# A change to a kernel

A Trainium2 kernel in raw Bass for eight cores. Each change is traced through the code before it is run; then its result is given, and at the end why.

## The inputs

From the reference program:

~~~python
D_MODEL = 1024
BATCH = 1
SEQ = 1024
DEPTH = 1
D_MIX = D_MODEL
CONV_WIDTH = D_MIX // 2
CONV_K = 3
ATTN_HEADS = 8
HEAD_DIM = 64
ATTN_WIDTH = ATTN_HEADS * HEAD_DIM
IDX_HEADS = 8
IDX_DIM = 64
TOPK_MAX = 256
Q_BLOCK = 128
GROUP_DIM = 64
N_GROUPS = D_MIX // GROUP_DIM
NORM_EPS = 1e-6
NEG_INF = -1e30
IN_SPLIT_SIZES = (CONV_WIDTH, CONV_WIDTH, CONV_WIDTH, CONV_WIDTH,
                  ATTN_WIDTH, ATTN_WIDTH, ATTN_WIDTH, ATTN_WIDTH,
                  IDX_HEADS * IDX_DIM, IDX_DIM, IDX_HEADS)
IN_COLS = sum(IN_SPLIT_SIZES)
kernel_name = "hybrid_shortconv_dsa_alibi_adaln"
_drawn_inputs = setup_inputs
def setup_inputs(seed: int = 0) -> dict:
    key = jax.random.key(seed)
    ks = jax.random.split(key, 12)
    f32 = jnp.float32
    x = jax.random.normal(ks[0], (BATCH, SEQ, D_MODEL), f32)
    c = jax.random.normal(ks[1], (BATCH, D_MODEL), f32)
    w_ada = jax.random.normal(ks[2], (DEPTH, D_MODEL, 3 * D_MODEL), f32) * (0.5 * D_MODEL ** -0.5)
    b_ada = jax.random.normal(ks[3], (DEPTH, 3 * D_MODEL), f32) * 0.02
    w_in = jax.random.normal(ks[4], (DEPTH, D_MODEL, IN_COLS), f32) * (D_MODEL ** -0.5)
    conv_w = jax.random.normal(ks[5], (DEPTH, CONV_K, CONV_WIDTH), f32) * (CONV_K ** -0.5)
    conv_b = jax.random.normal(ks[6], (DEPTH, CONV_WIDTH), f32) * 0.02
    idx_k_gain = 1.0 + 0.02 * jax.random.normal(ks[7], (DEPTH, IDX_DIM), f32)
    idx_k_bias = 0.02 * jax.random.normal(ks[8], (DEPTH, IDX_DIM), f32)
    mix_norm_gain = 1.0 + 0.02 * jax.random.normal(ks[9], (DEPTH, D_MIX), f32)
    w_out = jax.random.normal(ks[10], (DEPTH, D_MIX, D_MODEL), f32) * (D_MIX ** -0.5)
    final_gain = 1.0 + 0.02 * jax.random.normal(ks[11], (D_MODEL,), f32)
    return {"x": x, "c": c, "w_ada": w_ada, "b_ada": b_ada, "w_in": w_in,
            "conv_w": conv_w, "conv_b": conv_b, "idx_k_gain": idx_k_gain,
            "idx_k_bias": idx_k_bias, "mix_norm_gain": mix_norm_gain,
            "w_out": w_out, "final_gain": final_gain}
def setup_inputs(seed=0):
    import zlib
    import numpy as np
    out = dict(_drawn_inputs(seed))
    spreads = {}
    factors = {'conv_b': 8.0,
     'idx_k_gain': 4.777,
     'idx_k_bias': 5.523,
     'mix_norm_gain': 8.0,
     'final_gain': 2.824}
    for name, (base, spread) in spreads.items():
        noise = np.random.default_rng([zlib.crc32(name.encode()), seed]).standard_normal(out[name].shape)
        drawn = base * np.exp(spread * noise) if base else spread * noise
        out[name] = __import__('jax').numpy.asarray(drawn.astype(out[name].dtype))
    for name, factor in factors.items():
        out[name] = (out[name] * factor).astype(out[name].dtype)
    return out
~~~

## The kernel

This version passes the check below. Parts that the changes do not touch are left out, as marked.

~~~python
from contextlib import ExitStack
import concourse.bass as bass
from concourse import mybir
CORES = 8
P = 128
S = 1024
DM = 1024
KT = DM // P
NT = S // P
HALF = 512
HD = 64
HEADS = 8
PAIRS = HEADS // 2
GROUPS = HALF // HD
CT = HALF // P
# ... lines 16 to 24 left out
CW = P + HALO
COL = {"cb": 0, "cc": 512, "cx": 1024, "cz": 1536, "q": 2048, "k": 2560, "v": 3072, "az": 3584, "qi": 4096}
COL_KI = 4608
KIW = HD + HEADS
V_C, V_SCALE, V_SHIFT, V_CW, V_CB, V_GAIN, V_KG, V_KB, V_OWN, V_END = 0, 8, 16, 24, 36, 40, 48, 49, 50, 52
# ... lines 30 to 34 left out
ACT = mybir.ActivationFunctionType
# ... lines 36 to 47 stand in the diff
    with ExitStack() as ctx:
# ... lines 49 to 52 left out
        def sem(name):
            return ctx.enter_context(nc.semaphore(name))
        def region(*spec):
# ... lines 56 to 63 stand in the diff
        k_raw, k_sq, z_k, ki_s, qi2, qi_raw, _, over_first = region(
            ("k_raw", [P, S], F32), ("k_sq", [P, NT, HD], F32), ("z_k", [P, NT, HD], F32), ("ki_s", [P, S], F32R),
            ("qi2", [P, PAIRS, 2, 2, P], F32R), ("qi_raw", [P, S], F32), ("before_over", [P, S], F32),
# ... lines 67 to 75 left out
        _, wki_cat, wki_raw, wi_cat, centre, centre_gain = region(
            ("before_wki", [P, 6 * S], F32), ("wki_cat", [P, KT, P], F32R), ("wki_raw", [P, KT, KIW], F32),
            ("wi_cat", [P, KT, 2 * HEADS], F32R), ("centre", [P, 2, HD], F32), ("centre_gain", [P, P], F32))
        _, k2_raw, k2_hi = region(("before_k2", [P, 4 * S], F32), ("k2_raw", [P, SLAB], F32), ("k2_hi", [P, SLAB], F32R))
        _, k2_lo = region(("before_k2_lo", [P, 4 * S], F32), ("k2_lo", [P, SLAB], F32R))
        k_s = sb("k_s", [P, HEADS, S], F32R)
        (ring_raw,) = region(("ring_raw", [P, SLOTS, SLAB], F32))
        ring_lo = sb("ring_lo", [P, SLOTS, SLAB], F32R)
        ring_hi = sb("ring_hi", [P, SLOTS, SLAB], F32R)
        (h_raw,) = region(("h_raw", [P, KT, 2, CW], F32))
        h_own = sb("h_own", [P, KT, 2, CW], F32R)
# ... lines 87 to 90 left out
        (silu_row,) = region(("silu_row", [P, S], F32))
        z_gate = sb("z_gate", [P, 2, HALF], F32)
        ident = sb("ident", [P, P], F32)
        ones = sb("ones", [P, 1], F32)
        vec = sb("vec", [P, V_END], F32)
# ... lines 96 to 99 left out
        silu_c = sb("silu_c", [P, 3, KT], F32)
        half_gain = sb("half_gain", [P, KT], F32)
# ... lines 102 to 127 left out
        y_sq, y_c, o_raw, tap_out = row(late_a, 0), row(late_a, 4), row(late_a, 5), late_a[:, 3, HALF:HALF + P]
        b_v2, b_v = row(late_a, 3), late_a[:, 5, HALF:S]
        conv_in = late_b[:, 0:2, 0:4 * CW].rearrange("p t (a c n) -> p t a c n", a=2, c=2)
        final_gain, x_own, gate_part, gate_all = (rows2(late_b, r) for r in (0, 2, 4, 6))
        result, scaled, fin_sq = rows2(late_a, 0), rows2(late_a, 2), rows2(late_a, 4)
        ps_l = ps("ps_l", [P, 2, S])
        ps_p = ps("ps_p", [P, 2, HALF])
        ps_m = ps("ps_m", [P, 2, HALF])
        vec_in = sem("vec_in")
        x_loaded = [sem(f"x_loaded{i}") for i in range(KT)]
        ki_in = sem("ki_in")
# ... lines 139 to 142 left out
        late_in = sem("late_in")
        stored = [sem("stored0"), sem("stored1")]
        const_step = sem("const_step")
# ... lines 146 to 150 left out
        silu_spread = sem("silu_spread")
# ... lines 152 to 157 left out
        mod_made = sem("mod_made")
# ... lines 159 to 163 left out
        w_low = sem("w_low")
        w_used = sem("w_used")
# ... lines 166 to 169 left out
        centre_scaled = sem("centre_scaled")
        centre_turned = sem("centre_turned")
        centre_done = sem("centre_done")
# ... lines 173 to 176 left out
        ki_z = sem("ki_z")
        ki_turned = sem("ki_turned")
# ... lines 179 to 183 left out
        k_low = sem("k_low")
        qi_copied = sem("qi_copied")
# ... lines 186 to 200 left out
        gate_added = sem("gate_added")
# ... lines 202 to 209 left out
        u_made = sem("u_made")
# ... lines 211 to 216 left out
        selected = sem("selected")
# ... lines 218 to 225 left out
        var_done = sem("var_done")
# ... lines 227 to 234 stand in the diff
        fin_base = sem("fin_base")
# ... lines 236 to 238 left out
        silu_saved = sem("silu_saved")
        own_scaled = sem("own_scaled")
# ... lines 241 to 247 stand in the diff
        own_low = sem("own_low")
# ... lines 249 to 260 left out
        def loaded(name):
            if name in APART:
                return apart_in[APART.index(name)], 16
            i = PLACE[name]
            return w_loaded[i % SLOTS], 16 * (i // SLOTS + 1)
        def part(ring, name, **shape):
            form = "p (k n) -> p k n" if shape else None
            if name == "k2":
# ... lines 269 to 278 stand in the diff
        def in_halves(t):
            return t.rearrange("p (h n) -> p h n", h=2)
# ... lines 281 to 290 left out
        def cols(half):
            return slice(half * HALF, (half + 1) * HALF)
        def bank_of_v(t):
            return ps_m[:, t, :] if t < 2 else ps_l[:, (t - 2) % 4 // 2, cols(t % 2)]
        def doubled(t):
            return t.rearrange("p (g c n) -> p g c n", c=2, n=HD)
# ... lines 297 to 300 left out
        def groups(t):
            return t.rearrange("p (g n) -> p g n", n=HD)
# ... lines 303 to 306 left out
        def _(sp):
            sp.dma_start(vec[:], vecs).then_inc(vec_in, 16)
            def load_x(kt):
                sp.dma_start(x_in[:, kt, :], xt[:, kt, :]).then_inc(x_loaded[kt], 16)
            def load(name):
                i = PLACE[name]
                if i >= SLOTS:
                    before = STREAM[i - SLOTS]
                    if before in SPLIT:
                        sp.wait_ge(w_used, USED[before] + 1)
                    else:
                        sp.wait_ge(gate_added, int(before[1:]) + 1)
                sp.dma_start(ring_raw[:, i % SLOTS, :], stream[i]).then_inc(w_loaded[i % SLOTS], 16)
            def load_ada(a, kt):
# ... lines 321 to 341 stand in the diff
                sp.dma_start(wv_raw[:, 2 * i:2 * i + 2, :], w_v[:, 2 * i:2 * i + 2, :]).then_inc(v_in[i], 16)
            for name in STREAM[PLACE["k3"] + 1:]:
# ... lines 344 to 360 stand in the diff
            for h in range(2):
                sp.wait_ge(stored[h], 16)
        @block.gpsimd
        def _(pool):
            G = nc.gpsimd
# ... lines 366 to 383 left out
            def slab_low(name):
                pool.wait_ge(w_high, SPLIT[name] + 1)
                G.tensor_tensor(part(ring_lo, name), part(ring_raw, name), part(ring_hi, name).bitcast(F32),
                                ALU.subtract).then_inc(w_low, 1)
# ... lines 388 to 401 left out
            link(G.tensor_scalar(score[:], score[:], own[:, 0:1], NEG, ALU.is_lt, ALU.mult))
            G.affine_select(out=score[:, OWN:S], in_=score[:, OWN:S], compare_op=ALU.is_ge, fill=NEG, base=0,
                            pattern=[[-1, P]], channel_multiplier=1).then_inc(const_done, 1)
# ... lines 405 to 410 stand in the diff
                two = slice(2 * i, 2 * i + 2)
                G.tensor_tensor(wv_lo[:, two, :], wv_raw[:, two, :], wv_hi[:, two, :].bitcast(F32),
                                ALU.subtract).then_inc(wv_low, 1)
# ... lines 414 to 417 left out
            pool.wait_ge(v_mm, NT // 2)
            G.memset(gate_part, 0.0).then_inc(gate_cleared, 1)
            G.iota(neg_dist, pattern=[[HALF, 2], [1, HALF]], base=-OWN, channel_multiplier=-1,
                   allow_small_or_imprecise_dtypes=True).then_inc(dist_made, 1)
# ... lines 422 to 428 stand in the diff
                G.tensor_tensor(gate_part, gate_part, part(ring_raw, f"g{k}", k=2, n=HALF), ALU.add).then_inc(gate_added, 1)
# ... lines 430 to 460 left out
            slab_low("cc3")
            slab_low("cx3")
            conv_taps(1)
# ... lines 464 to 471 stand in the diff
            act.wait_ge(vec_in, 16)
            A.activation(silu_c[:, 0, :], vec[:, V_C:V_C + KT], ACT.Tanh, scale=0.5).then_inc(silu_tanh, 1)
            def square(kt):
                act.wait_ge(x_loaded[kt], 16)
                if kt >= 4:
                    act.wait_ge(x_summed, kt - 3)
                A.activation(sq[:, sq_slot(kt), :], x_in[:, kt, :], ACT.Square).then_inc(x_sq, 1)
            def scaled_high(kt):
                act.wait_ge(mod_made, kt + 1)
                A.activation(h_hi[:, kt, :], x_in[:, kt, :], ACT.Copy, scale=mod[:, 0, kt:kt + 1]).then_inc(h_high, 1)
            def slab_high(name):
                act.wait_ge(*loaded(name))
# ... lines 484 to 506 stand in the diff
            A.activation(root[:, 0, :], ps_m[:, 0, 0:NT], ACT.Sqrt, scale=1.0 / DM, bias=eps[:, 0:1]).then_inc(r_root, 1)
            act.wait_ge(r_spread, 1)
            A.activation(in_halves(r_all[:]), ps_m[:], ACT.Copy).then_inc(r_copied, 1)
# ... lines 510 to 513 left out
            def own_shifted(kt):
                if kt == 0:
                    act.wait_ge(own_scaled, 1)
                act.wait_ge(mod_made, KT + kt + 1)
                A.activation(h_raw[:, kt, 0, :], h_raw[:, kt, 0, :], ACT.Identity, scale=mod[:, 0, kt:kt + 1],
                             bias=mod[:, 1, kt:kt + 1]).then_inc(own_made, 1)
            def turned_high(dst, src, turned, done):
                for half in range(2):
                    act.wait_ge(turned, half + 1)
                    A.activation(dst[:, 2 * half:2 * half + 2, :, 0, :], two_pairs(src, half), ACT.Copy).then_inc(done, 1)
            def values_weight_high(i):
                act.wait_ge(v_in[i], 16)
# ... lines 526 to 549 stand in the diff
            act.wait_ge(ki_var, 1)
            A.activation(root_k[:, 0, :], kvar[:], ACT.Sqrt, scale=1.0 / HD, bias=eps[:, 0:1]).then_inc(ki_root, 1)
            keys_high(0)
            slab_high("k3")
            values_weight_high(0)
            values_weight_high(1)
            act.wait_ge(ki_turned, 1)
            for half in range(2):
                A.activation(ki_s[0:HD, cols(half)], ps_l[0:HD, 0, cols(half)], ACT.Identity,
                             bias=vec[0:HD, V_KB:V_KB + 1]).then_inc(ki_high, 1)
            act.wait_ge(w_used, USED["qi3"] + 1)
            A.activation(doubled(qi_raw[:]), groups(ps_p[:, 0, :]).unsqueeze(2).to_broadcast([P, HEADS, 2, HD]),
                         ACT.Copy).then_inc(qi_copied, 1)
            values_weight_high(2)
            turned_high(qi2, ps_p, qi_turned, qi_high)
            for i in range(HEADS):
                act.wait_ge(scored, i + 1)
                A.activation(bank_of_score(i), bank_of_score(i), ACT.Relu).then_inc(relu_done, 1)
# ... lines 568 to 576 left out
            def value_high(t):
                act.wait_ge(v_mm, t + 1)
                if t == 0:
                    act.wait_ge(rel_added, HEADS)
                A.activation(v_s[:, t, :, 0:HD], groups(bank_of_v(t)), ACT.Copy, scale=root[:, 1, t:t + 1]).then_inc(v_high, 1)
# ... lines 582 to 584 left out
            def gate_slab(k):
                act.wait_ge(*loaded(f"g{k}"))
                A.activation(part(ring_raw, f"g{k}"), part(ring_raw, f"g{k}"), ACT.Copy,
                             scale=silu_c[:, 2, k:k + 1]).then_inc(gate_scaled, 1)
# ... lines 589 to 604 left out
            slab_high("q1")
            slab_high("q2")
            act.wait_ge(w_used, USED["cb3"] + 1)
# ... lines 608 to 617 stand in the diff
            act.wait_ge(bv_summed, 1)
            A.activation(b_v2[0:2, :], ps_p[0:2, 0, :], ACT.Copy).then_inc(bv_taken, 1)
            slab_high("cx1")
# ... lines 621 to 640 left out
            def turned_p_high(h):
                for half in range(2):
                    act.wait_ge(p_turned, 2 * h + half + 1)
# ... lines 644 to 654 stand in the diff
                    last = A.activation(rs[:, 0, 1, h:h + 1], var[:, 1, h:h + 1], ACT.Sqrt, scale=1.0 / HD,
                                        bias=tiny[:, h:h + 1])
                last.then_inc(rs_root, 1)
            def conv_started(t):
                act.wait_ge(u_made, t + 1)
                A.activation(conv_t[:, t * P:(t + 1) * P], u[:, t * CW + 2:t * CW + 2 + P], ACT.Identity,
                             scale=vec[:, V_CW + 2 * CT + t:V_CW + 2 * CT + t + 1],
                             bias=vec[:, V_CB + t:V_CB + t + 1]).then_inc(conv_first, 1)
            for h in range(HEADS):
# ... lines 664 to 666 left out
                if h == 0:
                    slab_high("cc3")
                    slab_high("cx3")
                if h < 2:
# ... lines 671 to 698 stand in the diff
            act.wait_ge(fin_base, 1)
            act.wait_ge(fin_squared, 2)
            A.activation(fin[:, 3:4], fin[:, 1:2], ACT.Sqrt, scale=1.0 / DM, bias=fin[:, 2:3]).then_inc(fin_root, 1)
        @block.vector
        def _(dve):
# ... lines 704 to 715 left out
            def modulate(a, kt, silu):
                dve.wait_ge(ada_in[kt], 16 * (a + 1))
                V.tensor_tensor_reduce(ada[:, kt, :], ada[:, kt, :], silu, 1.0,
                                       vec[:, (V_SCALE, V_SHIFT)[a] + kt:(V_SCALE, V_SHIFT)[a] + kt + 1],
                                       ALU.mult, ALU.add, mod[:, a, kt:kt + 1]).then_inc(mod_made, 1)
            def sum_square(kt):
                dve.wait_ge(x_sq, kt + 1)
                if kt > 1:
                    dve.wait_ge(x_summed, kt - 1)
                V.tensor_tensor(sq[:, 0, :], sq[:, 0, :], sq[:, sq_slot(kt), :], ALU.add).then_inc(x_summed, 1)
            def scaled_low(kt):
                dve.wait_ge(h_high, kt + 1)
# ... lines 728 to 748 stand in the diff
            def keys_low(c):
# ... lines 750 to 753 left out
            def turned_low(dst, src, high, done):
                for half in range(2):
                    dve.wait_ge(high, half + 1)
                    two = slice(2 * half, 2 * half + 2)
                    V.tensor_tensor(dst[:, two, :, 1, :], two_pairs(src, half), dst[:, two, :, 0, :].bitcast(F32),
# ... lines 759 to 788 stand in the diff
            dve.wait_ge(ki_root, 1)
            link(V.reciprocal(root_k[:, 1, :], root_k[:, 0, :]))
            V.tensor_tensor(z_k[:], ki_parts(1), root_k[:, 1, :].unsqueeze(2).to_broadcast([P, NT, HD]),
# ... lines 792 to 822 left out
            def queries_scaled():
                dve.wait_ge(w_used, USED["q3"] + 1)
                for half in range(2):
                    four = slice(4 * half, 4 * half + 4)
                    V.tensor_tensor(doubled(q_raw[:, half, :]),
# ... lines 828 to 838 stand in the diff
                link(V.tensor_scalar(junk[:], score[:], cand[:, 0:1].bitcast(F32), 0.0, ALU.is_ge, ALU.add,
# ... lines 840 to 889 left out
            def sum_out(pr):
# ... lines 891 to 903 left out
                for h in (2 * pr, 2 * pr + 1):
                    at = slice(h * HD, (h + 1) * HD)
# ... lines 906 to 908 left out
            def normalise(pr):
                dve.wait_ge(rs_root, pr + 2)
                two = slice(2 * pr, 2 * pr + 2)
                link(V.reciprocal(rs[:, 1, 1, two], rs[:, 0, 1, two]))
                for h in (2 * pr, 2 * pr + 1):
# ... lines 914 to 939 stand in the diff
                    dve.wait_ge(gate_spread, 1)
                    V.tensor_scalar(gate_all, ps_p[:], 1.0, None, ALU.mult).then_inc(gate_copied, 1)
# ... lines 942 to 945 left out
                    conv_norm()
# ... lines 947 to 958 stand in the diff
                dve.wait_ge(out_mm, h + 1)
                link(V.tensor_tensor(result[:, h, :], ps_p[:, h, :], gate_all[:, h, :], ALU.mult))
                V.tensor_tensor(result[:, h, :], result[:, h, :], x_own[:, h, :], ALU.add).then_inc(out_added, 1)
# ... lines 962 to 972 left out
        def _(pe):
            T = nc.tensor
            pe.wait_ge(const_step, 2)
            pe.wait_ge(silu_done, 1)
            for t in range(KT):
# ... lines 978 to 989 stand in the diff
# ... lines 990 to 996 left out
            def first_keys(c, kt):
                if kt == 0:
                    pe.wait_ge(w_low, SPLIT[f"k{c}"] + 1)
                    if c == 1:
                        pe.wait_ge(centre_done, 1)
                for half in range(2):
# ... lines 1003 to 1027 stand in the diff
                    last.then_inc(x_mm, 1)
            def keys_half(c, half, first=0, last=KT):
                for kt in range(first, last):
                    ins = keys(c, kt, half)
                if half == 1 and last == KT:
                    ins.then_inc(w_used, 1)
            def project_slab(group, i, dst):
                name = f"{group}{i}"
                pe.wait_ge(w_low, SPLIT[name] + 1)
                hi, lo = (part(r, name, k=2, n=HALF) for r in (ring_hi, ring_lo))
                for j in range(2):
                    kt = 2 * i + j
                    T.matmul(dst, own_tok(kt, 1), hi[:, j, :], start=(kt == 0), stop=False)
                    T.matmul(dst, own_tok(kt, 1), lo[:, j, :], start=False, stop=False)
                    last = T.matmul(dst, own_tok(kt, 0), hi[:, j, :], start=False, stop=(kt == KT - 1))
                last.then_inc(w_used, 1)
# ... lines 1044 to 1046 left out
            def turn(dst, src, n=4):
                for t in range(n):
                    last = T.transpose(dst[:, t * P:(t + 1) * P], src[:, t * P:(t + 1) * P], ident[:])
                return last
            def turn_heads(bank, src, half, done):
# ... lines 1052 to 1082 stand in the diff
                dst = ps_p[:, 1, 0:2 * HEADS]
# ... lines 1084 to 1095 stand in the diff
                    pe.wait_ge(k_low, 6)
                elif t == 2:
                    pe.wait_ge(rel_added, HEADS)
# ... lines 1099 to 1103 left out
                for i in range(3 * KT):
                    kt, (h, w) = i // 3, ((h_hi, wv_hi), (h_hi, wv_lo), (h_lo, wv_hi))[i % 3]
                    ins = T.matmul(dst, h[:, kt, tok], w[:, kt, :], start=(i == 0), stop=(i == 3 * KT - 1))
# ... lines 1107 to 1186 left out
            def weigh(h):
# ... lines 1188 to 1194 left out
                for kt in range(NT):
                    if kt % 4 == 0:
                        pe.wait_ge(pt_low, 2 * h + kt // 4 + 1)
                    for half in range(2):
                        last = T.matmul(dst, pt[:, h % 2, half, kt * P:(kt + 1) * P], v_s[:, kt, h, :],
# ... lines 1200 to 1217 stand in the diff
                    logits(h + 2)
# ... lines 1219 to 1230 left out
                if h == 4:
                    pe.wait_ge(gate_copied, 1)
                    pe.wait_ge(conv_tap, 2 * CT)
                    turn(ps_p[:, 1, :], conv_t).then_inc(conv_turned, 1)
                if h == 7:
                    pe.wait_ge(y_made, 1)
                    turn(ps_p[:, 0, :], y_c).then_inc(y_turned, 1)
            weigh(HEADS - 1)
            pe.wait_ge(y_made, 1 + 4)
            turn(ps_l[:, 1, 0:HALF], y_a, 2).then_inc(y_turned, 1)
            project_out(0)
            project_out(1)
            pe.wait_ge(y_made, 1 + 6)
# ... lines 1244 to 1252 stand in the diff
                project_out(KT - 1, [half])
def kernel(x, c, w_ada, b_ada, w_in, conv_w, conv_b, idx_k_gain, idx_k_bias, mix_norm_gain, w_out, final_gain):
# ... lines 1255 to 1261 left out
    x2, w, wa, wo = np.asarray(x)[0], tiles(np.asarray(w_in)[0]), tiles(np.asarray(w_ada)[0]), np.asarray(w_out)[0]
# ... lines 1263 to 1299 left out
    ins = {n: nc.dram_tensor(n, a.shape, F32, kind="ExternalInput").ap() for n, a in maps[0].items()}
# ... lines 1301 to 1305 left out
~~~

## The check

Each version is built for the chip and then run in the instruction-level simulator with its race detector on. The run must end, and the outputs must be finite and agree with the reference within bounds. A version can fail by a data race, a semaphore race, a deadlock, NaN or inf, wrong values, a read of memory that it has not written, or a refusal by the build. The simulator fills memory that was never written with NaN and refuses most reads of bytes that still belong to an earlier tile. The race detector takes semaphore waits and drains, with what follows from them, as order. Queue order serves between TensorE's matmuls and transposes, except in the row-tile case below; on another engine it does not order a compute instruction's write after an earlier compute instruction's read, whatever the distance. It also counts as data races, when nothing orders them, two engines on one PSUM bank and 32-partition quadrant, reads included; two matmuls from different row tiles of one tiling mode into one bank and quadrant; and two Pool instructions in which different Q7 cores both read or both write the same 16 partitions, the cores being counted from each operand's start partition. A wait on an engine's compute instruction covers its earlier compute instructions. Most reads of SBUF or PSUM bytes last written under another tensor's name are refused, padding included.

## Change 1, to the kernel above

~~~diff
--- before.py
+++ after.py
@@ -36,12 +36,11 @@
 SLAB = 1024
 SLOTS = 5
 STREAM = (["k0", "k1"] + [f"qi{i}" for i in range(4)] + ["k3"]
-          + [f"{n}{i}" for n in ("az", "cz", "cb", "q", "g") for i in range(4)]
-          + [n for t in range(CT) for n in (f"cc{t}", f"cx{t}")]
-          + [f"g{i}" for i in range(4, KT)] + [f"wo{i}" for i in (0, 1, 2, 3, 4, 7)])
-APART = ["wo5", "wo6"]
+          + [f"{n}{i}" for n in ("az", "cz", "cb", "q") for i in range(4)] + [f"g{i}" for i in range(KT)]
+          + [n for t in range(CT) for n in (f"cc{t}", f"cx{t}")] + [f"wo{i}" for i in range(3)])
+APART = [f"wo{i}" for i in range(3, KT)]
 PLACE = {n: i for i, n in enumerate(STREAM + APART)}
-SPLIT = {n: i for i, n in enumerate([n for n in STREAM if n[0] not in "gw"] + [f"wo{i}" for i in range(KT)])}
+SPLIT = {n: i for i, n in enumerate(n for n in STREAM if n[0] not in "gw")}
 USED = {n: i for i, n in enumerate(["k0", "k1"] + [f"qi{i}" for i in range(4)] + ["k2"] + list(SPLIT)[6:])}
 TAKEN = {1: 0, 0: 1, 2: 2, 3: 3}
 def build(nc, xt, xo, vecs, w_ki, w_ada, w_v, w_k2, stream, gate_bias, fgain_in, out):
@@ -56,8 +55,7 @@
             with ExitStack() as st:
                 return [sb(name, shape, dt, st) for name, shape, dt in spec]
         late_b, late_a = region(("late_b", [P, KT, S], F32), ("late_a", [P, KT, S], F32))
-        _, yt_hi, yt_lo = region(("before_yt", [P, (2 * KT - 2) * S], F32), ("yt_hi", [P, KT, P], F32R),
-                                 ("yt_lo", [P, KT, P], F32R))
+        _, yt = region(("before_yt", [P, (2 * KT - 2) * S], F32), ("yt", [P, KT, P], F32))
         h_both = sb("h_both", [P, 2, KT, S], F32R)
         h_lo, h_hi = h_both[:, 0], h_both[:, 1]
         (x_in,) = region(("x_in", [P, KT, S], F32))
@@ -227,8 +225,7 @@
         rs_root = sem("rs_root")
         y_made = sem("y_made")
         y_turned = sem("y_turned")
-        y_high = sem("y_high")
-        y_low = sem("y_low")
+        y_ready = sem("y_ready")
         out_mm = sem("out_mm")
         out_added = sem("out_added")
         fin_squared = sem("fin_squared")
@@ -241,7 +238,7 @@
         k2_high = sem("k2_high")
         silu_moved = sem("silu_moved")
         k2_low = sem("k2_low")
-        apart_in = [sem("apart_in0"), sem("apart_in1")]
+        apart_in = [sem(f"apart_in{i}") for i in range(len(APART))]
         u_clear = sem("u_clear")
         own_made = sem("own_made")
         own_high = sem("own_high")
@@ -269,10 +266,9 @@
                 slab = (k2_raw if ring is ring_raw else k2_hi if ring is ring_hi else k2_lo)[:]
             elif name in APART:
                 at = APART.index(name)
-                if ring is ring_hi:
-                    return (h_lo[:, 4:6, HALF:S], h_hi[:, 0:2, HALF:S])[at]
-                r = (2, 6)[at]
-                return (late_b if ring is ring_raw else h_lo)[:, r:r + 2, HALF:S]
+                if at == 4:
+                    return late_a[:, KT - 1, :].rearrange("p (k n) -> p k n", k=2)
+                return (late_b[:, 2:4, HALF:S], late_b[:, 4:6, HALF:S], late_b[:, 6:8, HALF:S], late_a[:, 0:2, HALF:S])[at]
             else:
                 slab = ring[:, PLACE[name] % SLOTS, :]
             return slab.rearrange(form, **shape) if form else slab
@@ -321,21 +317,37 @@
                 if a == 1:
                     sp.wait_ge(mod_made, kt + 1)
                 sp.dma_start(ada[:, kt, :], w_ada[a, kt]).then_inc(ada_in[kt], 16)
+            sp.dma_start(wki_raw[:].rearrange("p k n -> p (k n)"), w_ki).then_inc(ki_in, 16)
+            load_ada(0, 0)
             load_x(0)
-            load_ada(0, 0)
-            sp.dma_start(wki_raw[:].rearrange("p k n -> p (k n)"), w_ki).then_inc(ki_in, 16)
             load("k0")
+            load_ada(0, 1)
             load_x(1)
-            load_ada(0, 1)
             load("k1")
-            for kt in range(2, KT):
-                load_x(kt)
-                load_ada(0, kt)
+            load_ada(0, 2)
+            load_x(2)
+            load_ada(0, 3)
+            load_x(3)
+            load_ada(0, 4)
+            load_ada(0, 5)
+            load_x(4)
+            load_ada(0, 6)
+            load_x(5)
+            load_ada(0, 7)
+            load_x(6)
+            load_x(7)
             sp.dma_start(k2_raw[:], w_k2).then_inc(k2_in, 16)
-            for kt in range(KT):
+            for kt in range(3):
                 load_ada(1, kt)
-            for i in range(4):
-                load(f"qi{i}")
+            load("qi0")
+            load_ada(1, 3)
+            load("qi1")
+            load_ada(1, 4)
+            load_ada(1, 5)
+            load("qi2")
+            load_ada(1, 6)
+            load_ada(1, 7)
+            load("qi3")
             load("k3")
             for i in range(4):
                 sp.wait_ge(mod_made, KT + i + 1)
@@ -344,17 +356,17 @@
                 if name == "g0":
                     sp.wait_ge(gate_cleared, 1)
                     sp.dma_start(gate_part[0:1], gate_bias.rearrange("(a h n) -> a h n", a=1, h=2)).then_inc(bias_in, 16)
-                if name == "cx2":
+                if name == "wo0":
                     sp.wait_ge(v_mm, NT)
+                    sp.wait_ge(selected, 1)
                     for at, apart in enumerate(APART):
                         sp.dma_start(part(ring_raw, apart), stream[PLACE[apart]].rearrange("p (k n) -> p k n", k=2)
                                      ).then_inc(apart_in[at], 16)
-                if name == "wo7":
-                    sp.wait_ge(u_made, CT)
-                    sp.dma_start(x_own, xo.rearrange("p (h n) -> p h n", h=2)).then_inc(late_in, 16)
-                    sp.dma_start(final_gain, fgain_in.rearrange("(a h n) -> a h n", a=1, h=2).to_broadcast([P, 2, HALF])
-                                 ).then_inc(late_in, 16)
                 load(name)
+            sp.wait_ge(u_made, CT)
+            sp.dma_start(x_own, xo.rearrange("p (h n) -> p h n", h=2)).then_inc(late_in, 16)
+            sp.dma_start(final_gain, fgain_in.rearrange("(a h n) -> a h n", a=1, h=2).to_broadcast([P, 2, HALF])
+                         ).then_inc(late_in, 16)
             for h in range(2):
                 sp.wait_ge(out_done, h + 1)
                 sp.dma_start(out[:, h * HALF:(h + 1) * HALF], scaled[:, h, :]).then_inc(stored[h], 16)
@@ -405,6 +417,8 @@
             pool.wait_ge(mod_made, KT + 4)
             for i in range(4):
                 slab_low(f"qi{i}")
+            pool.wait_ge(k2_high, 1)
+            G.tensor_tensor(k2_lo[:], k2_raw[:], k2_hi[:].bitcast(F32), ALU.subtract).then_inc(k2_low, 1)
             slab_low("k3")
             for i in range(4):
                 pool.wait_ge(wv_high, i + 1)
@@ -422,7 +436,7 @@
             for i in range(4):
                 slab_low(f"q{i}")
             pool.wait_ge(bias_in, 16)
-            for k in range(KT // 2):
+            for k in range(KT):
                 pool.wait_ge(gate_scaled, k + 1)
                 if k > 0:
                     pool.wait_ge(gate_added, k)
@@ -464,8 +478,6 @@
             for t in range(2, CT):
                 conv_product(t)
                 conv_taps(t)
-            for i in range(KT):
-                slab_low(f"wo{i}")
         @block.scalar
         def _(act):
             A = nc.scalar
@@ -484,23 +496,25 @@
                 A.activation(part(ring_hi, name), part(ring_raw, name), ACT.Copy).then_inc(w_high, 1)
             act.wait_ge(const_step, 1)
             A.activation(tiny[:, 0:1], eps[:], ACT.Sqrt)
-            square(0)
-            act.wait_ge(silu_spread, 1)
-            A.activation(in_halves(silu_row[:]), ps_m[:], ACT.Copy).then_inc(silu_saved, 1)
-            scaled_high(0)
             act.wait_ge(ki_in, 16)
             A.activation(wki_cat[:, :, 0:HD], wki_raw[:, :, 0:HD], ACT.Copy).then_inc(ki_w_high, 1)
             A.activation(wi_cat[:, :, 0:HEADS], wki_raw[:, :, HD:KIW], ACT.Copy).then_inc(ki_w_high, 1)
+            act.wait_ge(silu_spread, 1)
+            A.activation(in_halves(silu_row[:]), ps_m[:], ACT.Copy).then_inc(silu_saved, 1)
+            act.wait_ge(x_loaded[0], 16)
+            scaled_high(0)
             slab_high("k0")
+            square(0)
             square(1)
             scaled_high(1)
             slab_high("k1")
-            for kt in range(2, KT):
+            for kt in range(2, KT - 2):
                 square(kt)
-                if kt < 6:
-                    scaled_high(kt)
-            scaled_high(6)
-            scaled_high(7)
+                scaled_high(kt)
+            square(KT - 2)
+            square(KT - 1)
+            scaled_high(KT - 2)
+            scaled_high(KT - 1)
             act.wait_ge(k2_in, 16)
             A.activation(k2_hi[:], k2_raw[:], ACT.Copy).then_inc(k2_high, 1)
             act.wait_ge(x_mm, 1)
@@ -526,24 +540,27 @@
                 act.wait_ge(mod_made, KT + 4 + i + 1)
                 two = slice(2 * i, 2 * i + 2)
                 A.activation(wv_hi[:, two, :], wv_raw[:, two, :], ACT.Copy).then_inc(wv_high, 1)
-            for kt in range(3):
+            def own_halves_high(a):
+                act.wait_ge(own_made, 4 * a + 4)
+                four = slice(4 * a, 4 * a + 4)
+                A.activation(h_own[:, four, 1, :], h_raw[:, four, 0, :], ACT.Copy).then_inc(own_high, 1)
+            for kt in range(4):
                 own_shifted(kt)
             act.wait_ge(k_raw_made, 1)
             A.activation(ps_l[:, 0, :], silu_row[:], ACT.Copy).then_inc(silu_moved, 1)
-            own_shifted(3)
             slab_high("qi0")
+            own_halves_high(0)
             keys_high(1)
             slab_high("qi1")
             own_shifted(4)
             own_shifted(5)
+            slab_high("qi2")
             own_shifted(6)
             own_shifted(7)
-            act.wait_ge(own_made, KT)
-            A.activation(h_own[:, :, 1, :], h_raw[:, :, 0, :], ACT.Copy).then_inc(own_high, 1)
+            own_halves_high(1)
             A.activation(shift2[:, :, 0], mod[:, 1, :], ACT.Copy).then_inc(shift_high, 1)
             act.wait_ge(ki_bias, 1)
             A.activation(k_raw[0:HD, :], k_raw[0:HD, :], ACT.Identity, bias=b_ki[0:HD, 0:1]).then_inc(ki_copied, 1)
-            slab_high("qi2")
             act.wait_ge(ki_tok, 1)
             A.activation(k_sq[:], ki_parts(0), ACT.Square).then_inc(ki_sq, 1)
             slab_high("qi3")
@@ -608,10 +625,12 @@
             A.activation(c_b[:], ps_p[:, 0, :], ACT.Copy).then_inc(cb_copied, 1)
             slab_high("q3")
             value_high(4)
-            for k in range(KT // 2):
+            for k in range(KT - 3):
+                gate_slab(k)
+            value_high(5)
+            for k in range(KT - 3, KT):
                 gate_slab(k)
             slab_high("cc0")
-            value_high(5)
             slab_high("cx0")
             slab_high("cc1")
             value_high(6)
@@ -644,11 +663,11 @@
                     if h >= 2:
                         act.wait_ge(pv_done, h - 1)
                     A.activation(pt[:, h % 2, 0, cols(half)], ps_l[:, 1, cols(half)], ACT.Copy).then_inc(pt_high, 1)
-            def mixed_high(n, first, last, bank):
+            def mixed(n, first, last, bank):
                 act.wait_ge(y_turned, n + 1)
                 for kt in range(first, last):
-                    A.activation(yt_hi[:, kt, :], bank[:, (kt - first) * P:(kt - first + 1) * P], ACT.Copy,
-                                 scale=half_gain[:, kt:kt + 1]).then_inc(y_high, 1)
+                    A.activation(yt[:, kt, :], bank[:, (kt - first) * P:(kt - first + 1) * P], ACT.Copy,
+                                 scale=half_gain[:, kt:kt + 1]).then_inc(y_ready, 1)
             def attention_root(pr):
                 act.wait_ge(var_done, 2 * (pr + 1) + (1 if pr >= 2 else 0))
                 for h in (2 * pr, 2 * pr + 1):
@@ -671,28 +690,17 @@
                     conv_copy(h + 2)
                 if h < CT:
                     conv_started(h)
-                if h == 3:
-                    slab_high("wo0")
-                    slab_high("wo1")
-                if h == 4:
-                    slab_high("wo2")
-                    slab_high("wo3")
-                if h == 5:
-                    slab_high("wo4")
-                    slab_high("wo5")
                 if h == 6:
                     act.wait_ge(var_done, 1 + 4)
                     A.activation(rs[:, 0, 0, :], var[:, 0, :], ACT.Sqrt, scale=1.0 / HD, bias=eps[:, 0:1]).then_inc(rs_root, 1)
                     attention_root(0)
                     attention_root(1)
-                    slab_high("wo6")
             attention_root(2)
-            mixed_high(0, 0, CT, ps_p[:, 0, :])
-            mixed_high(1, CT, CT + 2, ps_l[:, 1, 0:HALF])
-            slab_high("wo7")
+            mixed(0, 0, CT, ps_p[:, 0, :])
+            mixed(1, CT, CT + 2, ps_l[:, 1, 0:HALF])
             attention_root(3)
-            mixed_high(2, CT + 2, CT + 3, ps_l[:, 1, HALF:])
-            mixed_high(3, CT + 3, KT, ps_m[:, 0, :])
+            mixed(2, CT + 2, CT + 3, ps_l[:, 1, HALF:])
+            mixed(3, CT + 3, KT, ps_m[:, 0, :])
             for h in range(2):
                 act.wait_ge(out_added, h + 1)
                 A.activation(fin_sq[:, h, :], result[:, h, :], ACT.Square, accum_out=fin[:, h:h + 1]).then_inc(fin_squared, 1)
@@ -728,21 +736,29 @@
                 V.scalar_tensor_tensor(h_lo[:, kt, :], x_in[:, kt, :], mod[:, 0, kt:kt + 1], h_hi[:, kt, :].bitcast(F32),
                                        ALU.mult, ALU.subtract).then_inc(h_low, 1)
             silu_bank = ps_m[:].rearrange("p a n -> p (a n)")
+            dve.wait_ge(const_step, 7)
+            V.tensor_scalar(centre_gain[:], centre_gain[:], vec[:, V_KG:V_KG + 1], None, ALU.mult).then_inc(centre_scaled, 1)
             dve.wait_ge(silu_saved, 1)
             modulate(0, 0, silu_bank)
             scaled_low(0)
-            dve.wait_ge(const_step, 7)
-            V.tensor_scalar(centre_gain[:], centre_gain[:], vec[:, V_KG:V_KG + 1], None, ALU.mult).then_inc(centre_scaled, 1)
-            for kt in range(1, KT):
-                modulate(0, kt, silu_bank if kt < 6 else silu_row[:])
-                if kt < KT - 1:
-                    sum_square(kt)
+            dve.wait_ge(centre_turned, 1)
+            V.tensor_scalar(centre[:, 1, :], ps_p[:, 1, 0:HD], 1.0, None, ALU.mult).then_inc(centre_done, 1)
+            for kt in range(1, 4):
+                modulate(0, kt, silu_bank)
                 scaled_low(kt)
-                if kt == 3:
-                    dve.wait_ge(centre_turned, 1)
-                    V.tensor_scalar(centre[:, 1, :], ps_p[:, 1, 0:HD], 1.0, None, ALU.mult).then_inc(centre_done, 1)
-                if kt == KT - 2:
-                    sum_square(KT - 1)
+                sum_square(kt)
+            modulate(0, 4, silu_bank)
+            modulate(0, 5, silu_bank)
+            scaled_low(4)
+            sum_square(4)
+            modulate(0, 6, silu_bank)
+            scaled_low(5)
+            sum_square(5)
+            modulate(0, 7, silu_bank)
+            sum_square(6)
+            scaled_low(6)
+            sum_square(7)
+            scaled_low(7)
             def keys_scaled(c):
                 dve.wait_ge(w_used, USED[f"k{c}"] + 1)
                 V.tensor_tensor(bank_of_k(c), bank_of_k(c), in_halves(r_all[:]), ALU.mult).then_inc(k_scaled, 1)
@@ -759,30 +775,34 @@
                                     ALU.subtract).then_inc(done, 1)
             def shift(kt, silu=silu_row[:]):
                 modulate(1, kt, silu)
+            def own_halves_low(a):
+                dve.wait_ge(own_high, a + 1)
+                four = slice(4 * a, 4 * a + 4)
+                V.tensor_tensor(h_own[:, four, 0, :], h_raw[:, four, 0, :], h_own[:, four, 1, :].bitcast(F32),
+                                ALU.subtract).then_inc(own_low, 1)
             shift(0)
-            shift(1)
             dve.wait_ge(r_root, 1)
             V.reciprocal(root[:, 1, :], root[:, 0, :]).then_inc(r_inverse, 1)
-            dve.wait_ge(k2_high, 1)
-            V.tensor_tensor(k2_lo[:], k2_raw[:], k2_hi[:].bitcast(F32), ALU.subtract).then_inc(k2_low, 1)
+            shift(1)
             shift(2)
+            shift(3)
             dve.wait_ge(r_copied, 1)
             V.tensor_tensor(h_raw[:, :, 0, :], x_in[:, :, OWN - HALO:S],
                             r_all[:, OWN - HALO:S].unsqueeze(1).to_broadcast([P, KT, CW]), ALU.mult).then_inc(own_scaled, 1)
             dve.wait_ge(ki_mm, 1)
             dve.wait_ge(own_scaled, 1)
             V.tensor_tensor(k_raw[:], ps_l[:, 0, :], r_all[:], ALU.mult).then_inc(k_raw_made, 1)
-            shift(3)
             keys_scaled(1)
             dve.wait_ge(silu_moved, 1)
-            for kt in range(4, KT):
-                shift(kt, ps_l[:, 0, :])
+            shift(4, ps_l[:, 0, :])
+            shift(5, ps_l[:, 0, :])
             keys_low(1)
+            own_halves_low(0)
+            shift(6, ps_l[:, 0, :])
+            shift(7, ps_l[:, 0, :])
             dve.wait_ge(ki_bias_mm, 1)
             V.tensor_scalar(b_ki[0:HD, :], ps_l[0:HD, 0, 0:1], 1.0, None, ALU.mult).then_inc(ki_bias, 1)
-            dve.wait_ge(own_high, 1)
-            V.tensor_tensor(h_own[:, :, 0, :], h_raw[:, :, 0, :], h_own[:, :, 1, :].bitcast(F32),
-                            ALU.subtract).then_inc(own_low, 1)
+            own_halves_low(1)
             keys_scaled(0)
             dve.wait_ge(ki_sq, 1)
             V.tensor_reduce(kvar[:], k_sq[:], axis=mybir.AxisListType.X, op=ALU.add).then_inc(ki_var, 1)
@@ -828,11 +848,6 @@
                                     groups(ps_p[:, 1, :])[:, four, :].unsqueeze(2).to_broadcast([P, 4, 2, HD]),
                                     head_scale[:, four].unsqueeze(2).unsqueeze(3).to_broadcast([P, 4, 2, HD]),
                                     ALU.mult).then_inc(q_scaled, 1)
-            def gate_sum(k):
-                dve.wait_ge(*loaded(f"g{k}"))
-                dve.wait_ge(gate_added, k)
-                V.scalar_tensor_tensor(gate_part, part(ring_raw, f"g{k}", k=2, n=HALF), silu_c[:, 2, k:k + 1], gate_part,
-                                       ALU.mult, ALU.add).then_inc(gate_added, 1)
             link(V.memset(cand[:], 0))
             def bisect(i):
                 junk = over_first if i <= 2 else over
@@ -914,26 +929,14 @@
                     at = slice(h * HD, (h + 1) * HD)
                     V.scalar_tensor_tensor(y_a[:, at], o_raw[:, at], rs[:, 1, 1, h:h + 1], z_gate[:, 0, at], ALU.mult,
                                            ALU.mult).then_inc(y_made, 1)
-            def mixed_low(first, last, bank):
-                dve.wait_ge(y_high, last)
-                for kt in range(first, last):
-                    V.scalar_tensor_tensor(yt_lo[:, kt, :], bank[:, (kt - first) * P:(kt - first + 1) * P],
-                                           half_gain[:, kt:kt + 1], yt_hi[:, kt, :].bitcast(F32), ALU.mult,
-                                           ALU.subtract).then_inc(y_low, 1)
             value_low(7)
             turned_low(q2, ps_m, q_high, q_low)
             mask(0)
             mask(1)
-            gate_sum(4)
             for h in range(HEADS):
                 turned_p_low(h)
                 if h + 2 < HEADS:
                     mask(h + 2)
-                if h == 0:
-                    gate_sum(5)
-                if h == 1:
-                    gate_sum(6)
-                    gate_sum(7)
                 if h in (2, 4):
                     sum_out(h // 2 - 1)
                 if h == 3:
@@ -947,12 +950,8 @@
             normalise(0)
             normalise(1)
             normalise(2)
-            mixed_low(0, CT, ps_p[:, 0, :])
             sum_out(3)
-            mixed_low(CT, CT + 2, ps_l[:, 1, 0:HALF])
-            mixed_low(CT + 2, CT + 3, ps_l[:, 1, HALF:])
             normalise(3)
-            mixed_low(CT + 3, KT, ps_m[:, 0, :])
             dve.wait_ge(late_in, 32)
             dve.wait_ge(gate_copied, 1)
             for h in range(2):
@@ -978,12 +977,15 @@
                 last = T.matmul(ps_m[:, t // 4, t % 4 * P:(t % 4 + 1) * P], silu_c[:, 2, t:t + 1].to_broadcast([P, P]),
                                 ident[:], start=True, stop=True)
             last.then_inc(silu_spread, 1)
-            def keys(c, kt, half):
+            def keys(c, kt, half, parts=(0, 1)):
                 hi, lo = (part(r, f"k{c}", k=KT, n=P)[:, kt, :] for r in (ring_hi, ring_lo))
                 dst = bank_of_k(c)[:, half, :]
-                T.matmul(dst, hi, h_hi[:, kt, cols(half)], start=(kt == 0), stop=False)
-                T.matmul(dst, hi, h_lo[:, kt, cols(half)], start=False, stop=False)
-                return T.matmul(dst, lo, h_hi[:, kt, cols(half)], start=False, stop=(kt == KT - 1))
+                if 0 in parts:
+                    T.matmul(dst, hi, h_hi[:, kt, cols(half)], start=(kt == 0), stop=False)
+                    ins = T.matmul(dst, hi, h_lo[:, kt, cols(half)], start=False, stop=False)
+                if 1 in parts:
+                    ins = T.matmul(dst, lo, h_hi[:, kt, cols(half)], start=False, stop=(kt == KT - 1))
+                return ins
             def index_key(kt):
                 if kt == 0:
                     pe.wait_ge(ki_w_low, 1)
@@ -1003,25 +1005,21 @@
                     last = keys(c, kt, half)
                 if kt == KT - 1:
                     last.then_inc(w_used, 1)
+            pe.wait_ge(centre_scaled, 1)
+            T.transpose(ps_p[:, 1, 0:HD], centre_gain[0:HD, :], ident[0:HD, 0:HD]).then_inc(centre_turned, 1)
             for kt in range(KT):
                 index_key(kt)
                 first_keys(0, kt)
-                if kt == 0:
-                    pe.wait_ge(centre_scaled, 1)
-                    T.transpose(ps_p[:, 1, 0:HD], centre_gain[0:HD, :], ident[0:HD, 0:HD]).then_inc(centre_turned, 1)
                 if kt == KT - 1:
                     pe.wait_ge(r_inverse, 1)
                     for t in range(NT):
                         last = T.matmul(ps_m[:, t // 4, t % 4 * P:(t % 4 + 1) * P],
                                         root[:, 1, t:t + 1].to_broadcast([P, P]), ident[:], start=True, stop=True)
                     last.then_inc(r_spread, 1)
-                if kt == 1:
-                    first_keys(1, 0)
-                if kt >= 1:
-                    first_keys(1, kt)
-                if kt == 6:
+                first_keys(1, kt)
+                if kt == KT - 2:
                     pe.wait_ge(x_summed, KT - 1)
-                    pe.wait_ge(mod_made, 6)
+                    pe.wait_ge(mod_made, KT)
                     pe.wait_ge(silu_saved, 1)
                     for t in range(NT):
                         last = T.matmul(ps_m[:, 0, t:t + 1], sq[:, 0, t * P:(t + 1) * P], ones[:, 0:1], start=True, stop=True)
@@ -1052,31 +1050,32 @@
                 for h in range(4):
                     last = T.transpose(bank[:, half, h * P:(h + 1) * P], src[:, half, h * P:(h + 1) * P], ident[:])
                 last.then_inc(done, 1)
+            def keys_parts(c, half, which, first=0, last=KT):
+                for kt in range(first, last):
+                    ins = keys(c, kt, half, (which,))
+                return ins
             pe.wait_ge(r_copied, 1)
-            pe.wait_ge(k2_low, 1)
-            keys_half(2, 0)
-            keys_half(2, 1, 0, 2)
+            pe.wait_ge(k2_high, 1)
+            keys_parts(2, 0, 0)
+            keys_parts(2, 1, 0, 0, 4)
+            pe.wait_ge(own_low, 1)
+            pe.wait_ge(k_low, 2)
+            project_slab("qi", 0, ps_p[:, 0, :])
+            project_slab("qi", 1, ps_p[:, 0, :])
             pe.wait_ge(mod_made, 2 * KT)
             pe.wait_ge(k_raw_made, 1)
             for kt in range(KT):
                 last = T.matmul(ps_l[0:HD, 0, 0:1], wki_raw[:, kt, 0:HD], mod[:, 1, kt:kt + 1], start=(kt == 0),
                                 stop=(kt == KT - 1))
             last.then_inc(ki_bias_mm, 1)
-            keys_half(2, 1, 2, 4)
+            keys_parts(2, 1, 0, 4, 6)
+            pe.wait_ge(own_low, 2)
+            project_slab("qi", 2, ps_p[:, 0, :])
             pe.wait_ge(ki_copied, 1)
             for t in range(NT):
                 last = T.matmul(ps_l[:, 0, t * P:(t + 1) * P], k_raw[:, t * P:(t + 1) * P],
                                 centre[:].rearrange("p a n -> p (a n)"), start=True, stop=True)
             last.then_inc(ki_tok, 1)
-            pe.wait_ge(own_low, 1)
-            pe.wait_ge(k_low, 2)
-            project_slab("qi", 0, ps_p[:, 0, :])
-            project_slab("qi", 1, ps_p[:, 0, :])
-            project_slab("qi", 2, ps_p[:, 0, :])
-            pe.wait_ge(ki_z, 1)
-            for t in range(NT):
-                last = T.transpose(ps_l[0:HD, 0, t * P:(t + 1) * P], z_k[:, t, :], ident[:])
-            last.then_inc(ki_turned, 1)
             project_slab("qi", 3, ps_p[:, 0, :])
             pe.wait_ge(ki_w_low, 2)
             for kt in range(KT):
@@ -1084,12 +1083,19 @@
                 T.matmul(dst, own_tok(kt, 1), wi_cat[:, kt, :], start=(kt == 0), stop=False)
                 last = T.matmul(dst[:, 0:HEADS], own_tok(kt, 0), wi_cat[:, kt, 0:HEADS], start=False, stop=(kt == KT - 1))
             last.then_inc(wi_mm, 1)
-            keys_half(2, 1, 4, 5)
+            keys_parts(2, 1, 0, 6, 8)
+            pe.wait_ge(k2_low, 1)
+            keys_parts(2, 0, 1, 0, 4)
             pe.wait_ge(qi_copied, 1)
             turn_heads(ps_p, in_halves(qi_raw[:]), 0, qi_turned)
             pe.wait_ge(wi_taken, 1)
             turn_heads(ps_p, in_halves(qi_raw[:]), 1, qi_turned)
-            keys_half(2, 1, 5, KT)
+            pe.wait_ge(ki_z, 1)
+            for t in range(NT):
+                last = T.transpose(ps_l[0:HD, 0, t * P:(t + 1) * P], z_k[:, t, :], ident[:])
+            last.then_inc(ki_turned, 1)
+            keys_parts(2, 0, 1, 4, KT)
+            keys_parts(2, 1, 1).then_inc(w_used, 1)
             def value_passes(t):
                 if t == 0:
                     pe.wait_ge(wv_low, 4)
@@ -1200,18 +1206,13 @@
                                         start=(kt == 0 and half == 0), stop=(kt == NT - 1 and half == 1))
                 last.then_inc(pv_done, 1)
             def project_out(kt, halves=(0, 1)):
-                pe.wait_ge(w_low, SPLIT[f"wo{kt}"] + 1)
-                pe.wait_ge(y_low, max(kt + 1, CT))
-                hi, lo = (part(r, f"wo{kt}", k=2, n=HALF) for r in (ring_hi, ring_lo))
+                pe.wait_ge(*loaded(f"wo{kt}"))
+                pe.wait_ge(y_ready, kt + 1)
+                slab = part(ring_raw, f"wo{kt}", k=2, n=HALF)
                 for half in halves:
-                    dst = ps_p[:, half, :]
-                    T.matmul(dst, yt_hi[:, kt, :], hi[:, half, :], start=(kt == 0), stop=False)
-                    T.matmul(dst, yt_hi[:, kt, :], lo[:, half, :], start=False, stop=False)
-                    last = T.matmul(dst, yt_lo[:, kt, :], hi[:, half, :], start=False, stop=(kt == KT - 1))
+                    last = T.matmul(ps_p[:, half, :], yt[:, kt, :], slab[:, half, :], start=(kt == 0), stop=(kt == KT - 1))
                     if kt == KT - 1:
                         last.then_inc(out_mm, 1)
-                if kt < KT - 1 and halves[-1] == 1:
-                    last.then_inc(w_used, 1)
             for h in range(HEADS):
                 turn_p(h)
                 if h + 2 < HEADS:
@@ -1244,9 +1245,9 @@
             turn(ps_l[:, 1, HALF:], y_a[:, 2 * P:], 1).then_inc(y_turned, 1)
             project_out(2)
             project_out(CT - 1)
-            project_out(CT)
             pe.wait_ge(y_made, 1 + 8)
             turn(ps_m[:, 0, :], y_a[:, 3 * P:], 1).then_inc(y_turned, 1)
+            project_out(CT)
             project_out(CT + 1)
             for half in range(2):
                 project_out(KT - 2, [half])
~~~

### Trace

1. The diff, in order.
 - Names: `g0`–`g7` come before the conv slabs. `STREAM` ends with `wo0`–`wo2`, `APART` holds `wo3`–`wo7`, and `SPLIT` loses the wo slabs.
 - `yt_hi`/`yt_lo` become one F32 `yt`; `y_high`/`y_low` become `y_ready`; there are five `apart_in` semaphores.
 - `part`: raw places for apart slabs in `late_b` and `late_a`.
 - SP: new load order; apart loads at `wo0` behind `v_mm` and `selected`; `x_own` and `final_gain` last.
 - Pool: makes `k2_lo`, adds all eight gates, drops the wo lows.
 - ScalarE: startup order, `own_halves_high`, eight gates, `mixed`, no wo highs.
 - VectorE: startup order, all scale rows read `ps_m`, `own_halves_low`, no `gate_sum` or `mixed_low`.
 - TensorE: `keys` in parts, the centre transpose first, a new order of the k2, qi, bias, `ki_tok`, `qi_turned` and `ki_turned` work, fp32 output projection.

2. Ring places, with `SLOTS` = 5. The stream is k0,k1,qi0-3,k3 = 0..6, az 7..10, cz 11..14, cb 15..18, q 19..22, g 23..30, cc/cx 31..38, wo 39..41.
 - First reuse: qi3 (5, slot 0) waits `w_used` 1 for k0.
 - Middle: g5 (28) waits `gate_added` 1 for g0, and cc2 (35) waits 8 for g7.
 - Last: wo2 (41, slot 1) waits for cx2 (36).
 - `USED` keeps k0, k1, qi0-3, k2, k3 and so on, and TensorE increments in that order. The counts agree.

3. Could the eight gates stall? g4 (27) follows q3 (22), which cc0 needed at the same index before. g5–g7 wait `gate_added` 1..3, and Pool adds each as soon as `gate_scaled` rises. ScalarE has scaled g0–g4 by then, so no circle forms.

4. Apart places. wo3–wo5 take the right halves of `late_b` rows 2–7, and wo6 those of `late_a` rows 0–1. wo7 takes `late_a` row 7, and `yt` lies at 14·S, which is row 6. `x_own`, `gate_part`, `gate_all`, `result` are named through `rows2`, whose body is left out, as are further aliases on lines 102 to 127. DMA writes and TensorE reads both use the `late_*` names, behind `loaded`. Nothing printed contradicts these places.

5. Startup: does VectorE wait on something that needs it?
 - `square(4)` needs `x_summed` 1, given by `sum_square(1)`. `square(7)` needs 4, given by `sum_square(4)`, whose `scaled_low(4)` needs `h_high` 5, with `mod_made` 5 already there.
 - `scaled_low(6)` needs `h_high` 7, after `square(6)` and `square(7)`, both free by then.
 - TensorE overwrites `ps_m` at kt = 6 only after `mod_made` 8, so all eight `silu_bank` reads are over.
 - `centre_done` comes after `scaled_low(0)`, which needs nothing from the key loop.
 This circle does not exist.

6. k2 in parts. Half 0 gets part 0 for kt 0..7, then part 1 for 0..3 and 4..7. Half 1 gets part 0 for 0..3, 4..5, 6..7, then part 1 for 0..7. Each product occurs once, and `start` is set only in part 0 at kt = 0. By the Trainium skill's PSUM page a `first_mm` clears bits only in its own bank and quadrants, and each half is its own bank, so interleaving the two sums is sound.

7. Own halves. `project_slab("qi", 0)` and `1` read kt 0..3 after `own_low` 1; `qi2` reads kt 4,5 after `own_low` 2. The first waits on `own_made` 4 through `own_high` 1, the second on 8. VectorE reaches `own_halves_low(1)` after `ki_bias_mm`, which TensorE issues before its wait for `own_low` 2. The bias matmul follows `mod_made` 16, so the silu copy in `ps_l[:, 0, :]` has been read. That closes.

8. `k2_lo` on Pool follows `slab_low("qi3")`, which needs `w_high` for qi3. ScalarE gives that after `ki_tok` and the `k_sq` square. TensorE issues `ki_tok` ahead of `qi3` and ahead of its wait for `k2_low`. No circle here either.

9. The tail of that TensorE block, in queue order: `pe.wait_ge(k2_low, 1)`, `keys_parts(2, 0, 1, 0, 4)`, `pe.wait_ge(qi_copied, 1)`, `turn_heads(..., 0, qi_turned)`, `pe.wait_ge(wi_taken, 1)`, `turn_heads(..., 1, qi_turned)`, `pe.wait_ge(ki_z, 1)`, eight transposes, `last.then_inc(ki_turned, 1)`. Formerly the `ki_turned` transposes stood before `project_slab("qi", 3, ...)`. Does anything that raises `qi_copied` need `ki_turned`?

10. ScalarE after `ki_root`, unchanged by the diff: `keys_high(0)`, `slab_high("k3")`, `values_weight_high(0)`, `values_weight_high(1)`, then `act.wait_ge(ki_turned, 1)`, two `ki_high` activations, `act.wait_ge(w_used, USED["qi3"] + 1)`, and only then the activation with `.then_inc(qi_copied, 1)`. The first changed ScalarE hunk in this region ends at `slab_high("qi3")`, and the next begins near `c_b`, so the old order stands.

11. Values at the meeting point: `qi_copied` is 0, so TensorE stands at its wait for 1 and has not issued the z_k transposes. `ki_turned` is 0, so ScalarE stands at its wait for 1 and has not issued the qi copy. Could another instruction raise either? The printed code has one increment of each, these two. Could TensorE run ahead? The skill's TensorE page lets only LDWEIGHTS be pulled ahead of in-flight matmuls, and matmuls stay in program order, so the transposes cannot pass a sequencer wait. ScalarE's queue is strict FIFO. Each waits on the other for ever, whatever the timing.

12. The rest: `project_out` waits on `y_ready` kt+1, and `mixed` raises it once per kt to 8. Moving `project_out(CT)` behind the `y_made` 9 wait only delays it. F32 operands on both sides of the matmul are consistent. This lies beyond the stall.

13. Weighing: the unseen `late_a` tenants are only possible trouble and come later. The cycle `qi_copied` → `ki_turned` → `qi_copied` is certain on every schedule and is met early in the attention setup. The forecast is a hang.

Verdict before the run: it deadlocks (chance of passing: 3 in 100).

### Result

The version deadlocked.

~~~text
DeadlockException: Deadlock detected!
simulate(): machine quiescent with 59 timeline(s) still parked — deadlock:
  core 0 I-113: parked on SemWait { wait: SyncWait { sync_type: semaphore, id: 151, ant_name: Some("w_used"), wait_mode: sem_ge_imm, wait_value: Some(8), wait_reg: None }, receive_overhead_ns: 0 }
  core 0 I-1644: parked on SemWait { wait: SyncWait { sync_type: semaphore, id: 171, ant_name: Some("qi_copied"), wait_mode: sem_ge_imm, wait_value: Some(1), wait_reg: None }, receive_overhead_ns: 29 }
~~~

## Trying a fix

Steps 9 to 11 found it: core 0 I-1644 is TensorE parked at `qi_copied` 1, ahead of the transposes that raise `ki_turned`, for which ScalarE waits. I-113 is SP at `w_used` 8, k3's count, starved behind it. The transposes must precede that wait. `project_out` also lost its `CT` floor.

~~~diff
--- before.py
+++ after.py
@@ -1087,12 +1087,12 @@
             pe.wait_ge(k2_low, 1)
             keys_parts(2, 0, 1, 0, 4)
+            pe.wait_ge(ki_z, 1)
+            for t in range(NT):
+                last = T.transpose(ps_l[0:HD, 0, t * P:(t + 1) * P], z_k[:, t, :], ident[:])
+            last.then_inc(ki_turned, 1)
             pe.wait_ge(qi_copied, 1)
             turn_heads(ps_p, in_halves(qi_raw[:]), 0, qi_turned)
             pe.wait_ge(wi_taken, 1)
             turn_heads(ps_p, in_halves(qi_raw[:]), 1, qi_turned)
-            pe.wait_ge(ki_z, 1)
-            for t in range(NT):
-                last = T.transpose(ps_l[0:HD, 0, t * P:(t + 1) * P], z_k[:, t, :], ident[:])
-            last.then_inc(ki_turned, 1)
             keys_parts(2, 0, 1, 4, KT)
             keys_parts(2, 1, 1).then_inc(w_used, 1)
@@ -1208,5 +1208,5 @@
             def project_out(kt, halves=(0, 1)):
                 pe.wait_ge(*loaded(f"wo{kt}"))
-                pe.wait_ge(y_ready, kt + 1)
+                pe.wait_ge(y_ready, max(kt + 1, CT))
                 slab = part(ring_raw, f"wo{kt}", k=2, n=HALF)
                 for half in halves:
~~~

`ki_z` needs `ki_tok` and the root, all issued earlier, so TensorE raises `ki_turned`, then ScalarE gives `ki_high` and `qi_copied`. The floor `CT` makes `project_out(0)` wait until `mixed` has read all four parts of `ps_p[:, 0, :]`; `mixed` raises those four without the projection. The open risk is the new apart places in `late_a` and `late_b`, whose other tenants are partly left out, and a further order fault behind the stall. Passing is more likely than not. Chance of passing: 66 in 100.

The patched version passed the check.

The run confirms that the cycle is gone and that the new apart places hold in the simulator; the patched version was not run on a chip. The patch cures the stall. It gives up the late place of the `ki_turned` transposes and the start of `project_out(0)` behind `y_ready` 1. "The transposes must precede that wait" is too strong: moving the qi copy ahead of `act.wait_ge(ki_turned, 1)` would also cut this cycle. The lines that raise `wi_taken`, at which TensorE would then stand before the z_k transposes, are left out. No run tested the `CT` floor alone.

## Why change 1 failed

The rule comes from the code: each engine issues its stream in order, so two streams must not each stand at a wait whose increment lies behind the other's wait. Before the change, the place of the z_k transposes ahead of `pe.wait_ge(qi_copied, 1)` protected ScalarE's unchanged order.

A second rule decides the added floor: an engine may rewrite a PSUM bank only after another engine's last read in the same 32-partition quadrant of it. `mixed(0, ...)` reads four parts of `ps_p[:, 0, :]`, and only the fourth `y_ready` covers them all; formerly `max(kt + 1, CT)` did so. No run showed this race.

A chip would hang too (not run): the Trainium skill's page on debugging hangs lists unsatisfiable semaphore waits as a cause.

The trace in hindsight. The forecast was right, and by the real cause. Step 11 decided it, on the order that steps 9 and 10 set down.

Step 12 was too brief: `project_out(0)` waits only for `y_ready` 1 and then writes `ps_p[:, 0, :]`, from which `mixed(0, ...)` may still be reading the parts for kt 1 to 3. The failing run stopped before that point, and the patched version carries the floor, so no run shows the race. Step 4 rested on left-out aliases; the deadlock settled nothing about them, but the patched version keeps those places and passed.

To carry over. When a change reorders one engine's work around an unchanged engine, list for each moved increment the waits that now stand before it on its own queue. Check that what raises each of them does not lie behind the wait for the moved increment on the other queue, directly or through a further engine.
